# A change to a kernel

A Trainium2 kernel in raw Bass. Each change is traced through the code before it is run; then its result is given, and at the end why.

## The inputs

From the reference program:

~~~python
D_MODEL = 2048
BATCH = 1
SEQ = 512
DEPTH = 2
DEC_BATCH = 8
DEC_SEQ = 1
PAST_LEN = 512
PAGE_SIZE = 128
N_META = 16
NORM_EPS = 1e-6
POOL_WIDTH = D_MODEL // 2
POOL_WINDOWS = (2, 4, 8, 16)
POOL_GROUP = POOL_WIDTH // len(POOL_WINDOWS)
POOL_CTX = max(POOL_WINDOWS) - 1
ATTN_WIDTH = D_MODEL // 2
DA_HEADS = 8
DA_VDIM = ATTN_WIDTH // DA_HEADS
DA_QKDIM = DA_VDIM // 2
DA_SCALE = DA_QKDIM ** -0.5
ROT_DIM = DA_QKDIM // 4
ROPE_THETA = 500000.0
LAMBDA_INIT = 0.8 - 0.6 * math.exp(-0.3 * 0)
Q_BLOCK = 128
EVEN_SPLITS = [POOL_WIDTH, 2 * POOL_WIDTH, 2 * POOL_WIDTH + ATTN_WIDTH,
               2 * POOL_WIDTH + 2 * ATTN_WIDTH, 2 * POOL_WIDTH + 3 * ATTN_WIDTH]
EVEN_IN = 2 * POOL_WIDTH + 4 * ATTN_WIDTH
GLA_HEADS = 4
GLA_KW = D_MODEL // 2
GLA_VW = D_MODEL
GLA_KDIM = GLA_KW // GLA_HEADS
GLA_VDIM = GLA_VW // GLA_HEADS
GLA_RANK = 16
GLA_TAU = 16.0
GLA_CHUNK = 64
ODD_SPLITS = [GLA_KW, 2 * GLA_KW, 2 * GLA_KW + GLA_VW, 2 * GLA_KW + 2 * GLA_VW]
~~~

The reference program's inputs, by name, type and shape:

~~~text
x_prompt: float32 [1, 512, 2048]
x_sample: float32 [8, 1, 2048]
cache_k: float32 [40, 128, 8, 128]
cache_v: float32 [40, 128, 8, 128]
state_pool: float32 [8, 15, 1024]
state_gla: float32 [8, 4, 256, 512]
page_table: int32 [8, 4]
meta_tokens: float32 [16, 2048]
pre_norm_0: float32 [2048]
post_norm_0: float32 [2048]
w_in_0: float32 [2048, 6144]
pool_w_0: float32 [4, 256, 256]
pool_scale_0: float32 [1024]
lambda_q1_0: float32 [64]
lambda_k1_0: float32 [64]
lambda_q2_0: float32 [64]
lambda_k2_0: float32 [64]
subln_0: float32 [128]
w_out_0: float32 [2048, 2048]
pre_norm_1: float32 [2048]
post_norm_1: float32 [2048]
w_in_1: float32 [2048, 6160]
gla_wa2_1: float32 [16, 1024]
gla_ba_1: float32 [1024]
gla_norm_1: float32 [512]
w_out_1: float32 [2048, 2048]
~~~

## The kernel

This version passes the check below. Parts that the changes do not touch are left out, as marked.

~~~python
from contextlib import ExitStack
import numpy as np
import concourse.bass as bass
from concourse import mybir
F32 = mybir.dt.float32
F32R = mybir.dt.float32r
I32 = mybir.dt.int32
ALU = mybir.AluOpType
ACT = mybir.ActivationFunctionType
AX = mybir.AxisListType
P = 128
D = 2048
KT = D // P
HC = KT // 2
META, SEQ, NB = 16, 512, 8
TP = META + SEQ
T = TP + NB
TH = T // 2
TT = 4
TAIL = TP - TT * P
TB = T - TT * P
EPS = 1e-6
NH, PAIRS = 8, 4
# ... lines 24 to 26 left out
CTX = 15
GH, GK, GV, RANK, TAU = 4, 256, 512, 16, 16.0
SUB = 32
PRE0, POST0, PRE1, POST1, PSC, BA, GN, SUBG, SUBG8 = 0, 16, 32, 48, 64, 72, 80, 84, 85
# ... lines 31 to 38 left out
    def __init__(self, sem, phases, by=1):
        self.sem, self.by, self.start, self.names, start = sem, by, {}, {}, 0
# ... lines 41 to 46 left out
    def before(self, phase, name, i=0):
# ... lines 48 to 54 left out
PAIR_TILES = ["qA", "kA", "qB", "kB", "vA", "gA", "vB", "gB", "u0", "u1", "p0", "p1"]
# ... lines 56 to 80 left out
ATTN = [f"{t}A" for t in range(5)] + ["0B", "1B", "s"] + [f"{t}B" for t in range(2, 5)]
SCORES = [x for x in ATTN if x != "s"]
N_OUT0 = len(PAIR_TILES) * PAIRS
# ... lines 84 to 89 stand in the diff
def constants():
    ident = np.eye(P)
    causal = np.where(np.arange(P)[None, :] <= np.arange(P)[:, None], 0.0, -1e30)
    rot = np.zeros((P, P))
    rows = np.arange(P) % 64
    for r in range(P):
        if rows[r] < 8:
            rot[r + 8, r] = -1.0
        elif rows[r] < 16:
            rot[r - 8, r] = 1.0
    pos = np.concatenate([np.arange(TP), np.full(NB, 512)]).astype(np.float64)
    inv = 500000.0 ** (-(np.arange(8) * 2.0) / 16)
    ang = pos[None, :] * inv[rows % 8][:, None]
    on = (rows < 16)[:, None]
    cos, sin = np.where(on, np.cos(ang), 1.0), np.where(on, np.sin(ang), 0.0)
    tail = np.zeros((P, 16 + 16 + 2 + 16 + 2))
    for m in range(2):
        for t in range(TAIL):
            r = TAIL * m + t
            tail[r, t] = 1.0
            tail[r, 16:32] = np.where(np.arange(TAIL) <= t, 0.0, -1e30)
            tail[r, 32 + m] = 1.0
# ... lines 112 to 118 stand in the diff
    lower = (np.arange(P)[:, None] <= np.arange(P)[None, :]).astype(float)
    fold = (np.arange(P)[:, None] % 32 == np.arange(NB)[None, :]).astype(float)
    lower = np.concatenate([lower, fold], 1)
    return [np.ascontiguousarray(a, dtype=np.float32) for a in (both, first, lower)]
def build(nc, A, O, n_both, n_first, n_second):
    y_prompt, y_sample, k_prompt, v_prompt, pool_prompt, gla_prompt, k_sample, v_sample, pool_sample, gla_sample = O
    ctx = ExitStack()
    with ctx:
        def sb(name, shape, dt=F32, where=ctx):
            return where.enter_context(nc.sbuf_tensor(name, shape, dt))
        def sem(name):
            return ctx.enter_context(nc.semaphore(name))
        h_dram = nc.dram_tensor("h_residual", [2, KT, P, T], F32, kind="Internal").ap()
        q_dram = nc.dram_tensor("q_sample_rows", [PAIRS, NB, 2 * P], F32, kind="Internal").ap()
        sn_dram = nc.dram_tensor("new_key_scores", [PAIRS, NB, 4], F32, kind="Internal").ap()
        vs_dram = nc.dram_tensor("v_sample_rows", [GH, NB, GV], F32, kind="Internal").ap()
        xhi = sb("xhi", [P, KT, T], F32R)
        xlo = sb("xlo", [P, KT, T], F32R)
        mix = sb("mix", [P, KT, T])
        wraw = sb("wraw", [P, 2, HC, P])
        whi = sb("whi", [P, 4, HC, P], F32R)
        wlo = sb("wlo", [P, 4, HC, P], F32R)
        both = sb("both", [P, n_both])
        cols = sb("cols", [P, 96])
        rstd = sb("rstd", [P, 2, TH])
# ... lines 144 to 150 stand in the diff
        proj = [ctx.enter_context(nc.psum_tensor(f"proj{i}", [P, 2, 512], F32)) for i in range(2)]
        score = ctx.enter_context(nc.psum_tensor("score", [P, 1024], F32))
        scratch = [ctx.enter_context(nc.psum_tensor(f"scratch{i}", [P, 512], F32)) for i in range(2)]
        banks = [proj[0][:, 0, :], proj[0][:, 1, :], proj[1][:, 0, :], proj[1][:, 1, :],
# ... lines 155 to 157 left out
        s_xin = [sem(f"s_xin{i}") for i in range(5)]
        s_xt = sem("s_xt")
        s_xd, s_xa = sem("s_xd"), sem("s_xa")
# ... lines 161 to 166 stand in the diff
        s_ss, s_rstd = sem("s_ss"), sem("s_rstd")
        s_hst, s_hld = sem("s_hst"), sem("s_hld")
        s_yt, s_hn = sem("s_yt"), sem("s_hn")
# ... lines 170 to 243 left out
        stage = ExitStack()
# ... lines 245 to 247 left out
        stage = ExitStack()
        sb0 = lambda name, shape, dt=F32: sb(name, shape, dt, stage)
        first = sb0("first", [P, n_first])
# ... lines 251 to 287 left out
        stage = ExitStack()
# ... lines 289 to 293 left out
        stage = ExitStack()
# ... lines 295 to 316 left out
        sst = [sb1(f"sst{i}", [P, 2, GV]) for i in range(2)]
        vb = [sb1(f"vb{i}", [P, GV]) for i in range(2)]
        stage.close()
# ... lines 320 to 325 stand in the diff
        def wchunk(w, col, kc, width=P):
            return w[kc * HC * P:(kc + 1) * HC * P, bass.ds(col, width)].rearrange("(k p) n -> p k n", p=P)
        def pair_col(i, g):
# ... lines 329 to 334 left out
        def y_buffer(i):
            i %= 15
            return wraw[:, i // 2, 4 * (i % 2):4 * (i % 2) + 4, :] if i < 4 else ybuf[:, i - 4]
        def pieces(i):
            two = [(scratch[0][:], scratch[1][:]), (proj[1][:, 0, :], proj[1][:, 1, :]),
                   (proj[0][:, 0, :], proj[0][:, 1, :]), (score[:, 0:512], score[:, 512:1024])]
            return two[i % 4]
        block = ctx.enter_context(nc.Block())
        @block.sync
        def _(sp):
# ... lines 345 to 350 stand in the diff
            sp.dma_start(xin[0][0:META, :], mt).then_inc(s_xin[0], 16)
            sp.dma_start(xin[0][META:P, :], xp[0:P - META, :]).then_inc(s_xin[0], 16)
            sp.dma_start(xin[4][0:TAIL, :], xp[SEQ - TAIL:SEQ, :]).then_inc(s_xin[4], 16)
            sp.dma_start(xin[4][TAIL:TB, :], xs).then_inc(s_xin[4], 16)
# ... lines 355 to 360 left out
            sp.wait_ge(s_xa, 6)
            sp.wait_ge(s_tok, 5)
            sp.wait_ge(s_cols, 1)
            sp.dma_start(first[:], A["first"]).then_inc(s_c0, 16)
            sp.dma_start(pages[:], A["page_table"].rearrange("b (o n) -> o (b n)", o=1)).then_inc(s_c0, 16)
            for i, name in enumerate(("lambda_q1_0", "lambda_k1_0", "lambda_q2_0", "lambda_k2_0")):
                sp.dma_start(lam4[:, i, :], A[name].rearrange("(o n) -> o n", o=1).to_broadcast([P, 64])).then_inc(s_c0, 16)
            ck = A["cache_k"].rearrange("n p h e -> n p (h e)")
            cv = A["cache_v"].rearrange("n p h e -> n p (h e)")
            def pair(g, skip=0):
# ... lines 371 to 373 left out
                def fetch(cache, b, ready, src=None):
                    src = src or pages_of(cache, b)
                    sp.wait_ge(*ready)
                    for pg in range(NPG):
                        sp.dma_start(kv[b % KB][:, pg, :], src[pg]).then_inc(s_kv[b % KB], 16)
                def fetch_q(b):
                    sp.dma_start(qb[b % KB][:], q_dram[bass.ds(g, 1), b, :].to_broadcast([P, 2 * P])).then_inc(s_qb[b % KB], 16)
                for c in range(skip, 24):
# ... lines 382 to 400 left out
                    if skip and c == 5:
                        sp.dma_start(h_dram[0].rearrange("k p t -> p k t"), mix[:]).then_inc(s_hst, 16)
                    if c == 13:
                        dst = sn_dram[bass.ds(g, 1)].rearrange("o b c -> (o b) c")
                        sp.wait_ge(s_snr, g + 2)
                        sp.dma_start(dst, small2[TAIL:TB, 0:4]).then_inc(s_sns, 16)
                    if c == 14:
                        src = sn_dram[bass.ds(g, 1)].rearrange("o b (c e) -> (o b c) e", e=1)
                        sp.wait_ge(s_sns, g * 16 + 16)
                        sp.dma_start(small2[0:4 * NB, 40:41], src).then_inc(s_sn, 16)
# ... lines 411 to 421 left out
            def head(s):
                for c in range(24):
                    load(N_HEAD + c // 2 + 12 * s, c % 2, w_in1, head_col(c // 2, s))
                    if c == 2:
                        sp.wait_ge(s_hn, KT)
                        src = A["gla_wa2_1"][:, bass.ds((s + 1) * GK - GK, GK)]
                        sp.wait_ge(*freed_back("head", "G11", s))
                        sp.dma_start(wa2[:], src).then_inc(s_wa2, 16)
# ... lines 430 to 434 left out
            for i in range(20):
# ... lines 436 to 443 left out
                else:
                    sp.dma_start(yp[SEQ - TAIL:SEQ, f], cut(0, TAIL)).then_inc(s_yout[i < 5], 16)
                    sp.dma_start(ys[:, f], cut(TAIL, TB)).then_inc(s_yout[i < 5], 16)
# ... lines 447 to 451 left out
        def _(pool):
            def lo(c, slot, width=P):
                kc = slot % 2
                pool.wait_ge(s_hi, c + 1)
                pool.tensor_tensor(wlo[:, slot, :, 0:width], wraw[:, kc, :, 0:width],
                                   whi[:, slot, :, 0:width].bitcast(F32), ALU.subtract).then_inc(s_lo, 1)
# ... lines 458 to 464 left out
            pool.sem_inc(s_lo, 2)
# ... lines 466 to 472 left out
            def out_proj(r, n0, i, par, last=False, narrow=False):
                n, slot = n0 + 2 * i + par, (2 * (n0 + par) + 2) % 4
# ... lines 475 to 497 left out
            for par in range(2):
                out_proj(3, N_OUT1, 0, par)
            with pool.Fori(1, KT // 2 - 1) as i:
                for par in range(2):
                    out_proj(3, N_OUT1, i, par)
            out_proj(3, N_OUT1, KT // 2 - 1, 0)
            out_proj(3, N_OUT1, KT // 2 - 1, 1, last=True)
        @block.scalar
        def _(act):
            chain = Chain(s_a, act)
            def split(n, kc, par, width=P):
# ... lines 509 to 514 stand in the diff
                act.activation(sq_of[j] if src.shape[1] == T else (tz, te)[j][:], src, ACT.Square).then_inc(s_sq, 1)
            def finish_rms(r):
                act.wait_ge(s_ss, r + 1)
                chain.link(act.activation(rstd[:], score2[:, :, 0:TH], ACT.Ln, scale=1.0 / D, bias=eps))
                act.activation(rstd[:], rstd[:], ACT.Exp, scale=-0.5).then_inc(s_rstd, 1)
            act.preload_act_table_set("natural_log_exp_and_others")
            for name, r, n in (("pre_norm_0", PRE0, 16), ("post_norm_0", POST0, 16), ("pre_norm_1", PRE1, 16),
# ... lines 522 to 525 left out
            act.sem_inc(s_tile, 2)
            act.sem_inc(s_fa, 2)
            for s_credit in (s_kout, s_qk, s_snr, *s_vout, s_uout, exp_done.sem, *s_sout, s_gout):
                act.sem_inc(s_credit, 1)
            squares = [x[:].rearrange("p k t -> p (k t)")[:, a:a + D] for x, a in ((xhi, 0), (xhi, D), (xhi, 2 * D), (xhi, 3 * D), (xlo, 0))]
            for i in range(1, 20, 2):
# ... lines 532 to 536 left out
                if i < 12:
                    act.wait_ge(s_xt, i + 1)
                    act.copy(mix[:, 4 * kq:4 * kq + 4, tt * P:tt * P + w],
                             banks[i % 8].rearrange("p (k t) -> p k t", k=4)[:, :, 0:w]).then_inc(s_xa, 1)
# ... lines 541 to 543 left out
            act.wait_ge(s_xa, 6)
            act.wait_ge(s_cols, 1)
            for k in range(KT):
                act.activation(xhi[:, k, :], mix[:, k, :], ACT.Copy, scale=cols[:, PRE0 + k:PRE0 + k + 1]).then_inc(s_xhi, 1)
# ... lines 548 to 555 left out
            def sigmoid(phase, name, n, i):
                act.wait_ge(s_evac, n + 3)
# ... lines 558 to 560 left out
            def x_hi(stage, a, b):
                for i in range(a, b):
                    k = X_ORDER[stage][i]
                    if i == 0:
                        act.wait_ge(s_tile, (N_OUT0 if stage == "out0" else N_OUT1) + 2)
                        act.wait_ge(*(free_d.at("pair", "PO11", PAIRS - 2) if stage == "out0" else (s_head, GH - 1)))
# ... lines 567 to 574 left out
                    act.activation(xhi[:, k, :], mix[:, k, :], ACT.Copy).then_inc(s_xhi, 1)
            def pair(g, last=False):
                n0 = 12 * g
                def k_rows(hb):
# ... lines 579 to 581 left out
                    act.copy(ktok[:], bank_of("pair", "KT0" + x)[:].rearrange("p (t e) -> p t e", t=TT)).then_inc(s_fa, 1)
# ... lines 583 to 585 left out
                    act.copy(qk_tok[0:TB, :, hb, :], bank_of("pair", "KT1" + x)[0:TB, 0:2 * P].rearrange("p (a e) -> p a e", a=2)).then_inc(s_fa, 1)
# ... lines 587 to 589 left out
                    act.dma_start(k_sample[:, 0, bass.ds(h, 1), :].rearrange("b o e -> b (o e)"), qk_tok[TAIL:TB, 1, hb, :]).then_inc(s_qk, 16)
                    act.dma_start(q_dram[bass.ds(g, 1), :, hb * P:(hb + 1) * P].rearrange("o b e -> (o b) e"), qk_tok[TAIL:TB, 0, hb, :]).then_inc(s_qk, 16)
                def v_rows(hb):
# ... lines 593 to 595 left out
                    act.copy(vtok[hb][:, 0:TT, :], bank_of("pair", "VT0" + x)[:].rearrange("p (t e) -> p t e", t=TT)).then_inc(s_fa, 1)
                    act.wait_ge(*full.at("pair", "VT1" + x, g))
                    act.copy(vtok[hb][0:TB, TT, :], bank_of("pair", "VT1" + x)[0:TB, 0:P]).then_inc(s_fa, 1)
# ... lines 599 to 601 left out
                    act.dma_start(v_sample[:, 0, bass.ds(h, 1), :].rearrange("b o e -> b (o e)"), vtok[hb][TAIL:TB, TT, :]).then_inc(s_vout[hb], 16)
# ... lines 603 to 616 left out
                def o_rstd(hb):
                    x, half = "AB"[hb], TP // 2
                    for a in range(2):
                        act.wait_ge(*full.at("pair", f"SS{a}{x}", g))
                        act.activation(pd[:, a * half:(a + 1) * half], bank_of("pair", f"SS{a}{x}")[:, 0:half], ACT.Ln,
                                       scale=1.0 / P, bias=eps).then_inc(s_fa, 1)
                    act.wait_ge(*free_a.at("pair", f"SS1{x}", g))
# ... lines 624 to 630 stand in the diff
                        act.dma_start(pw[:], A["pool_w_0"][bass.ds(g, 1)].rearrange("o (c p) d -> p (o c) d", p=P)).then_inc(s_pw, 16)
                    if s == 5: k_rows(0)
                    if s == 9: k_rows(1)
# ... lines 634 to 646 left out
                    if s == 21:
                        act.wait_ge(*full.at("pair", "UT", g))
                        act.wait_ge(s_uout, 32 * g + 1)
                        act.copy(utok[0:TB, :], bank_of("pair", "UT")[0:TB, 0:256]).then_inc(s_fa, 1)
                        act.wait_ge(*free_a.at("pair", "UT", g))
                        act.dma_start(pool_prompt[0, :, bass.ds(g * 256, 256)], utok[1:TAIL, :]).then_inc(s_uout, 16)
                        act.dma_start(pool_sample[:, CTX - 1, bass.ds(g * 256, 256)], utok[TAIL:TB, :]).then_inc(s_uout, 16)
# ... lines 654 to 670 left out
                if last:
                    x_hi("out0", 2, 5)
# ... lines 673 to 677 left out
            pair(PAIRS - 1, last=True)
            x_hi("out0", 5, KT)
            for s_out, n in ((s_kout, 32), (s_qk, 96), (s_vout[0], 48), (s_vout[1], 48), (s_uout, 32)):
# ... lines 681 to 691 stand in the diff
                with act.Fori(1, KT // 2 - 1) as i:
                    for par in range(2):
                        out_proj(r, n0, i, par)
                out_proj(r, n0, KT // 2 - 1, 0)
                out_proj(r, n0, KT // 2 - 1, 1, last=not narrow, narrow=narrow)
# ... lines 697 to 699 left out
            out_stage(1, N_OUT0, True)
            split(N_HEAD, 0, 1)
            split(N_HEAD, 1, 1)
            finish_rms(1)
            for k in range(KT):
                act.wait_ge(s_hn, k + 1)
                act.dma_start(h_dram[1, k], mix[:, k, :]).then_inc(s_hst, 16)
                act.activation(xhi[:, k, :], mix[:, k, :], ACT.Copy, scale=cols[:, PRE1 + k:PRE1 + k + 1]).then_inc(s_xhi, 1)
# ... lines 708 to 711 left out
            def head(s, last_head=False):
# ... lines 713 to 734 left out
                def o_rows(c):
                    c0, w = c * P, P if c < TT else TAIL
                    act.wait_ge(*full.at("head", f"OC{c}", s))
                    act.copy(og[:, :, c0:c0 + w], bank_of("head", f"OC{c}")[:, 0:4 * w].rearrange("p (v t) -> p v t", v=4)).then_inc(s_fa, 1)
                def v_rows(j):
                    act.wait_ge(*full.at("head", f"VT0{j}", s))
                    act.copy(gv[:, 0:TT, j * P:(j + 1) * P], bank_of("head", f"VT0{j}")[:].rearrange("p (t e) -> p t e", t=TT)).then_inc(s_fa, 1)
                    act.wait_ge(*full.at("head", f"VT1{j}", s))
                    act.copy(gv[0:TB, TT, j * P:(j + 1) * P], bank_of("head", f"VT1{j}")[0:TB, 0:P]).then_inc(s_fa, 1)
                def fetch_s(b):
# ... lines 745 to 748 left out
                    act.dma_start(vb[i][:], vs_dram[bass.ds(s, 1), b, :].to_broadcast([P, GV])).then_inc(s_vb[i], 16)
# ... lines 750 to 755 left out
                def store_s(b):
                    i = b % 2
                    act.wait_ge(s_snew, 8 * s + b + 1)
# ... lines 759 to 764 stand in the diff
                    if c == 4:
                        act.wait_ge(s_refs, s + 1)
                        act.activation(elast[:], lastr[:], ACT.Exp)
                        act.activation(eg[:], gb[:, :, TP:T], ACT.Exp, scale=1.0 / TAU).then_inc(s_last, 1)
                    if c in (2, 4, 6, 8): v_rows((c - 2) // 2)
                    if c == 9:
                        act.wait_ge(*free_a.at("head", "VT13", s))
                        act.dma_start(vs_dram[bass.ds(s, 1)].rearrange("o b v -> (o b) v"), gv[TAIL:TB, TT, :]).then_inc(s_vs, 16)
# ... lines 773 to 835 left out
            def turned_h(i):
                w = P if i % 5 < TT else TB
# ... lines 838 to 840 left out
                act.copy(y_buffer(i)[0:w], pieces(i)[1][0:w].rearrange("p (k e) -> p k e", k=4)).then_inc(s_hc, 1)
# ... lines 842 to 848 left out
        @block.tensor
        def _(pe):
            def matmul(out, lhsT, rhs, start=True, stop=True):
# ... lines 852 to 870 stand in the diff
                pe.wait_ge(s_evac, n + 1)
                for i, kt in enumerate(X_ORDER[stage]):
                    kc, k = kt // HC, kt % HC
# ... lines 874 to 887 stand in the diff
                    matmul(score2[:, a, 0:TH], ones, acc[:, a * TH:(a + 1) * TH], stop=False)
                pe.wait_ge(s_sq, KT * r)
                for a in range(2):
                    last = matmul(score2[:, a, 0:TH], ones, te[:, a, :], start=False)
                last.then_inc(s_ss, 1)
                pe.wait_ge(s_ss, r + 1)
                pe.sem_inc(s_acc, 1)
            pe.wait_ge(s_const, 16)
            for i in range(20):
                tt, kq = TILE_ORDER[i // 4], i % 4
                w = P if tt < TT else TB
# ... lines 899 to 904 left out
                if i >= 8:
                    pe.wait_ge((s_xd, s_xa)[i % 2], (i - 8) // 2 + 1)
# ... lines 907 to 914 left out
            def pair(g):
# ... lines 916 to 926 left out
                def run(op):
# ... lines 928 to 950 left out
                    if kind in ("RQ", "RK"):
                        a = int(op[2])
                        pe.wait_ge(s_c0, 96)
                        pe.wait_ge(s_evac, n0 + 2 * hb + (kind == "RK") + 3)
# ... lines 955 to 964 left out
                    elif kind == "VT":
                        pe.wait_ge(s_evac, n0 + 4 + 2 * hb + 3)
# ... lines 967 to 993 left out
                    elif kind == "SS":
                        a, half = int(op[2]), TP // 2
# ... lines 996 to 1003 left out
                    elif op == "UT":
                        pe.wait_ge(s_evac, n0 + 9 + 3)
# ... lines 1006 to 1059 left out
            def out_proj(n0, stage):
                first_tile(n0, n0 % 2, stage)
                for n in range(n0 + 1, n0 + KT):
                    for kc in range(2):
# ... lines 1064 to 1069 stand in the diff
            pe.wait_ge(*free_d.before("head", BY_DVE["head"][0], 0))
            pe.wait_ge(s_lo, 2 * N_LR + 4)
            for k in range(KT):
                pe.wait_ge(s_sq, KT + k + 1)
                for a in range(2):
                    last = matmul(score2[:, a, 0:TH], ones, (tz, te)[k % 2][:, a, :], start=k == 0, stop=k == KT - 1)
                last.then_inc(s_acc, 1)
                pe.wait_ge(s_x, X_SPLIT["in1"] + k + 1)
                w = (k // HC, k % HC)
                for a in range(2):
                    x, out = slice(a * TH, (a + 1) * TH), scratch[a][0:RANK, 0:TH]
                    matmul(out, wlo[:, w[0], w[1], 0:RANK], xhi[:, k, x], start=k == 0, stop=False)
                    matmul(out, whi[:, w[0], w[1], 0:RANK], xlo[:, k, x], start=False, stop=False)
                    lr = matmul(out, whi[:, w[0], w[1], 0:RANK], xhi[:, k, x], start=False, stop=k == KT - 1)
                if k == KT - 1:
                    lr.then_inc(s_tile, 1)
# ... lines 1086 to 1095 stand in the diff
            def head(s):
                n0 = N_HEAD + 12 * s
                def job(name):
# ... lines 1099 to 1107 left out
                def run(op):
# ... lines 1109 to 1125 left out
                    elif kind == "VT":
                        j = int(op[3])
                        pe.wait_ge(s_evac, n0 + j + 3)
# ... lines 1129 to 1201 left out
            for i in range(2):
                if i == 1:
                    pe.wait_ge(s_evac, N_OUT1 + KT + 1)
# ... lines 1205 to 1207 left out
            for i in range(20):
                if i in (2, 15):
                    pe.wait_ge(s_evac, N_OUT1 + KT + 2)
# ... lines 1211 to 1218 left out
                turned(pieces(i)[0], i, mix).then_inc(s_fT, 1)
        @block.vector
        def _(dve):
            chain = Chain(s_vc, dve)
# ... lines 1223 to 1229 stand in the diff
                    dve.scalar_tensor_tensor(out=dst, in0=src, scalar=scale, in1=rstd[:], op0=ALU.mult, op1=ALU.mult).then_inc(s_evac, 1)
                dve.wait_ge(s_evac, n + 3)
            def x_lo(stage, a, b, scale_col=None):
                for i in range(a, b):
                    k = X_ORDER[stage][i]
                    dve.wait_ge(s_xhi, X_SPLIT[stage] + i + 1)
                    if scale_col is None:
                        dve.tensor_tensor(xlo[:, k, :], mix[:, k, :], xhi[:, k, :].bitcast(F32), ALU.subtract).then_inc(s_x, 1)
# ... lines 1238 to 1244 stand in the diff
            dve.sem_inc(s_init, 1)
            for i in list(range(0, 12, 2)) + list(range(12, 20)):
                tt, kq = TILE_ORDER[i // 4], i % 4
                w = P if tt < TT else TB
                dve.wait_ge(s_xt, i + 1)
                dve.tensor_copy(mix[:, 4 * kq:4 * kq + 4, tt * P:tt * P + w],
                                banks[i % 8].rearrange("p (k t) -> p k t", k=4)[:, :, 0:w]).then_inc(s_xd, 1)
                if i == 4:
                    dve.wait_ge(s_v, 1)
                    link(dve.tensor_copy(cols[:, 0:85], banks[7][:, 0:85]))
                    dve.tensor_scalar(cols[:, SUBG8:SUBG8 + 1], cols[:, SUBG:SUBG + 1], 1.0 - LAM_INIT, None, ALU.mult).then_inc(s_cols, 1)
                    dve.wait_ge(s_cols, 1)
            x_lo("in0", 0, 12, PRE0)
# ... lines 1258 to 1260 left out
            dve.wait_ge(s_tok, 6)
            for tt in range(TT + 1):
                w = P if tt < TT else TB
# ... lines 1264 to 1269 stand in the diff
            dve.tensor_copy(rstd[:], score2[:, :, 0:TH]).then_inc(s_rstd, 1)
            dve.memset(qblk[:], 0.0)
            dve.memset(pds[:], 0.0)
            dve.memset(ub[:, :, 0:META], 0.0)
            dve.wait_ge(s_lam, 2)
            link(dve.tensor_tensor(lam[:, 0:1], lam[:, 6:7], lam[:, 7:8], ALU.subtract))
            link(dve.tensor_scalar(lam[:, 1:2], lam[:, 0:1], LAM_INIT, -1.0, ALU.add, ALU.mult))
# ... lines 1277 to 1280 left out
            def pair(g):
                n0 = 12 * g
                os = small[:, 32:48]
                def gate(name, dst):
                    dve.wait_ge(*sigmoid_ready.at("pair", name, g))
                    link(dve.tensor_tensor(dst, tzf, tef, ALU.mult))
                def rope_start(n, dst):
                    evac(n, n % 2, tz[:])
                    link(dve.tensor_tensor(dst[:], tzf, cos, ALU.mult))
                def rope_end(op, x, dst):
                    for a in range(2):
                        c = slice(a * TH, (a + 1) * TH)
                        dve.wait_ge(*full.at("pair", f"{op}{a}{x}", g))
                        dve.tensor_tensor(te[:, a, :], bank_of("pair", f"{op}{a}{x}")[:, 0:TH], sin[:, c], ALU.mult).then_inc(s_fd, 1)
# ... lines 1295 to 1324 left out
                def probs_out(t, hb):
                    x, buf = "AB"[hb], pdT[(5 * hb + t) % 2]
                    dve.wait_ge(*full.at("pair", f"PT{t}{x}", g))
                    src = bank_of("pair", f"PT{t}{x}")
                    if t < TT:
                        dve.tensor_copy(buf[:, 0:(t + 1) * P], src[:, 0:(t + 1) * P]).then_inc(s_fd, 1)
                    else:
                        dve.tensor_copy(buf[:, 0:TT * TAIL], src[:, 0:TT * TAIL])
                        dve.tensor_copy(buf[0:TAIL, TT * TAIL:(TT + 1) * TAIL], src[0:TAIL, TT * TAIL:(TT + 1) * TAIL]).then_inc(s_fd, 1)
# ... lines 1334 to 1352 left out
                def own_key_scores():
# ... lines 1354 to 1356 left out
                    dve.tensor_reduce(small2[0:TB, 0:4], tef[0:TB, 0:2 * P].rearrange("p (m d) -> p m d", d=64), AX.X, ALU.add).then_inc(s_snr, 1)
                def pooled_rows():
                    w = 2 << g
                    dve.wait_ge(*full.at("pair", "SG", g))
                    src = bank_of("pair", "SG")[:, 0:2 * NB * CTX].rearrange("p (b r) -> p b r", r=CTX)
                    dve.tensor_reduce(small[:, 16:32], src[:, :, CTX - (w - 1):CTX], AX.X, ALU.add).then_inc(s_fd, 1)
                def window_means():
                    w = 2 << g
                    dve.wait_ge(*full.at("pair", "UT", g))
                    for j in range(2):
                        u = ub[:, j, 0:META + TP]
                        src, x = u, 1
                        for step in range(g + 1):
                            dst = win[step % 2]
# ... lines 1371 to 1373 left out
                            src, x = dst, 2 * x
# ... lines 1375 to 1409 left out
                def sample_values():
                    dve.wait_ge(*full.at("pair", "W", g))
                    src = bank_of("pair", "W").rearrange("p (i n) -> p i n", i=2)
# ... lines 1413 to 1428 left out
                for s in range(24):
# ... lines 1430 to 1479 left out
                    if s == 22:
                        value_rows(1)
                        gate("p0", mix[:, 2 * g, :])
                        pooled_out(0)
                    if s == 23:
                        last_pair = g == PAIRS - 1
                        if last_pair:
                            x_lo("out0", 0, 2)
                        sample_values()
                        if last_pair:
                            x_lo("out0", 2, 4)
                        mix_head(1)
                        sample_mix()
                        if last_pair:
                            dve.sem_inc(s_mix, 1)
                        gate("p1", mix[:, 2 * g + 1, :])
                        pooled_out(1)
# ... lines 1497 to 1502 stand in the diff
                        k = 2 * i + par
# ... lines 1504 to 1510 stand in the diff
            def add_residual(r, k):
                dve.wait_ge(s_yt, r * KT + k + 1)
                dve.wait_ge(s_hld, 16 * r + 16)
                dve.tensor_tensor(mix[:, k, :], mix[:, k, :], hbuf[:, k, :], ALU.add).then_inc(s_hn, 1)
            out_stage(1, N_OUT0, POST0)
            dve.wait_ge(s_rstd, 2)
            dve.sem_inc(s_evac, 1)
            for k in range(KT + 2):
                if k < KT:
                    scaled(0, k)
                if 1 <= k <= KT:
# ... lines 1522 to 1527 stand in the diff
            dve.wait_ge(s_tile, N_LR + 3)
            for a in range(2):
                dve.tensor_tensor(lrT[:, a * TH:(a + 1) * TH], scratch[a][0:RANK, 0:TH], rstd[0:RANK, a, :], ALU.mult).then_inc(s_lr, 1)
            dve.wait_ge(s_c1, 16)
            dve.wait_ge(s_hst, 16 + 16 * KT)
            def head(s, last_head=False):
                n0 = N_HEAD + 12 * s
                def two(buf, j):
                    return buf[:, j, :].rearrange("p (a t) -> p a t", a=2)
                def gate(v):
                    dve.wait_ge(*sigmoid_ready.at("head", f"g{v}", s))
                    link(dve.tensor_tensor(tile_at(mix, 4 * s + v), tzf, tef, ALU.mult))
                def decay_logits(j):
# ... lines 1541 to 1545 left out
                    dve.sem_inc(s_zg, 1)
# ... lines 1547 to 1564 left out
                def distances(c):
# ... lines 1566 to 1569 left out
                    else:
                        x = gb[:, :, TT * P:TP]
                        dve.tensor_tensor(eq[:, :, 0:TAIL], x, x[:, :, 7:8].to_broadcast([P, 2, TAIL]), ALU.subtract).then_inc(dq_ready.sem, 1)
# ... lines 1573 to 1586 left out
                def masked(c):
                    w = P if c < TT else TAIL
                    src = bank_of("head", f"SK{c}")
# ... lines 1590 to 1594 left out
                    dve.tensor_copy(kd[0:w, :], src[0:w, P:3 * P]).then_inc(s_fd, 1)
                def update(c):
                    for j in range(2):
                        dve.wait_ge(*full.at("head", f"SU{c}{j}", s))
                        src = bank_of("head", f"SU{c}{j}")
                        if c == 0:
                            dve.tensor_copy(state[:, j, :], src[:]).then_inc(s_fd, 1)
# ... lines 1602 to 1612 left out
                for c in range(24):
                    tile, done_tile = c // 2, c % 2 == 1
                    kind = HEAD_TILES[tile]
                    if done_tile:
                        par = (1 + tile) % 2
# ... lines 1618 to 1677 left out
                for v in range(4):
                    link(dve.scalar_tensor_tensor(out=og[:, v, :], in0=og[:, v, :], scalar=cols[:, GN + v:GN + v + 1], in1=r, op0=ALU.mult, op1=ALU.mult))
                    m = tile_at(mix, 4 * s + v)
                    last = dve.tensor_tensor(m, m, og[:, v, :], ALU.mult)
                    if v < 3:
                        link(last)
                        if last_head:
                            dve.sem_inc(s_mix, 1)
                            x_lo("out1", 7 + v, 8 + v)
# ... lines 1687 to 1689 left out
                chain.enter(s, HEAD_LINKS)
                head(s)
                chain.leave(GH - 1)
# ... lines 1693 to 1698 stand in the diff
            for i in range(20):
                tt = i % 5
                w = P if tt < TT else TB
# ... lines 1702 to 1727 left out
~~~

## The check

Each version is built for the chip and then run in the instruction-level simulator with its race detector on. The run must end, and the outputs must be finite and agree with the reference within bounds. A version can fail by a data race, a semaphore race, a deadlock, NaN or inf, wrong values, a read of memory that it has not written, or a refusal by the build. The simulator fills memory that was never written with NaN and refuses most reads of bytes that still belong to an earlier tile.

## Change 1, to the kernel above

~~~diff
--- before.py
+++ after.py
@@ -84,6 +84,11 @@
 N_LR = N_OUT0 + KT
 N_HEAD = N_LR + 1
 N_OUT1 = N_HEAD + len(HEAD_TILES) * GH
+FIRST_TILES = (0, N_OUT0, N_OUT1)
+def tail_count(n):
+    return n + 1 if isinstance(n, int) and n < N_LR else n
+def raw_halves_after(n):
+    return 1 + (4 if n + 1 == N_LR else 2 if n + 1 in FIRST_TILES else 0)
 X_SPLIT = {"in0": 0, "out0": KT, "in1": 2 * KT, "out1": 3 * KT}
 X_ORDER = {"in0": list(range(KT)), "out0": [0, 1, 2, 3, 4, 5, 8, 9, 10, 11, 12, 13, 6, 14, 15, 7],
            "in1": list(range(KT)), "out1": list(range(KT))}
@@ -112,7 +117,8 @@
     for r in range(4 * NB):
         tail[r, 34 + r // 2] = 1.0
         tail[r, 50 + r % 2] = 1.0
-    both = np.concatenate([ident, np.ones((P, P))], 1)
+    stack = (np.arange(P)[:, None] % 32 == np.arange(TB)[None, :]).astype(float)
+    both = np.concatenate([ident, np.ones((P, P)), stack], 1)
     first = np.concatenate([causal, rot, cos, sin, tail], 1)
     count = np.stack([1.0 / np.minimum(w, np.arange(16) + 1) for w in (2, 4, 8, 16)]).reshape(1, 64)
     first = np.concatenate([first, np.repeat(count, P, 0)], 1)
@@ -144,7 +150,9 @@
         tz = sb("tz", [P, 2, TH])
         te = sb("te", [P, 2, TH])
         stat = sb("stat", [P, 32])
-        ident, ones = both[:, 0:P], both[:, P:2 * P]
+        xtail = sb("xtail", [P, KT, TB])
+        parts = sb("parts", [P, P])
+        ident, ones, stack = both[:, 0:P], both[:, P:2 * P], both[:, 2 * P:2 * P + TB]
         tzf = tz[:].rearrange("p a t -> p (a t)")
         tef = te[:].rearrange("p a t -> p (a t)")
         rstdf = rstd[:].rearrange("p a t -> p (a t)")
@@ -161,6 +169,8 @@
         s_raw = [sem("s_raw0"), sem("s_raw1")]
         s_hi, s_lo = sem("s_hi"), sem("s_lo")
         s_tile = sem("s_tile")
+        s_xtail, s_rawread = sem("s_xtail"), sem("s_rawread")
+        s_parts, s_pcopy = sem("s_parts"), sem("s_pcopy")
         s_evac = sem("s_evac")
         s_xhi, s_x = sem("s_xhi"), sem("s_x")
         s_sq, s_acc = sem("s_sq"), sem("s_acc")
@@ -320,6 +330,10 @@
         w_in0, w_out0, w_in1, w_out1 = A["w_in_0"], A["w_out_0"], A["w_in_1"], A["w_out_1"]
         eps, one = stat[:, 0:1], stat[:, 1:2]
         score2 = score[:].rearrange("p (b n) -> p b n", b=2)
+        def tile_out(par):
+            return proj[par][:].rearrange("p b n -> p (b n)")[:, 0:T].rearrange("p (a t) -> p a t", a=2)
+        def parts_of(par):
+            return proj[par][:, 1, P:2 * P]
         sq_of = [tzf, tef]
         def tile_at(buf, i, a=0, b=T):
             return buf[:, bass.ds(i, 1), a:b].rearrange("p o t -> p (o t)")
@@ -345,6 +359,7 @@
             def load(n, kc, w, col, width=P):
                 src = wchunk(w, col, kc, width)
                 sp.wait_ge(s_lo, 2 * n + kc + 1)
+                sp.wait_ge(s_rawread, 2 * n + kc + 1)
                 sp.dma_start(wraw[:, kc, :, 0:width], src).then_inc(s_raw[kc], 16)
             xp, xs, mt = A["x_prompt"][0], A["x_sample"].rearrange("b s d -> (b s) d"), A["meta_tokens"]
             sp.dma_start(both[:], A["both"]).then_inc(s_const, 16)
@@ -509,6 +524,9 @@
                 act.wait_ge(s_raw[kc], n * 16 + 16)
                 act.wait_ge(s_tile, n + 1)
                 act.activation(whi[:, 2 * par + kc, :, 0:width], wraw[:, kc, :, 0:width], ACT.Copy).then_inc(s_hi, 1)
+            def copy_parts(count, par):
+                act.wait_ge(s_parts, count)
+                act.copy(parts[:], parts_of(par)).then_inc(s_pcopy, 1)
             def square(r, j, k, src, ready=None):
                 if not (isinstance(k, int) and r == 1 and k < 2):
                     act.wait_ge(s_acc, (r - 1) * KT + k - 1)
@@ -624,7 +642,11 @@
                     act.activation(pd[:, 0:TP], pd[:, 0:TP], ACT.Exp, scale=-0.5).then_inc(ro_ready.sem, 1)
                 for s in range(24):
                     tile = (s + 2) // 2
+                    if s % 2 == 0 and s:
+                        copy_parts(n0 + s // 2 + 1, (s // 2) % 2)
                     split(n0 + tile, s % 2, tile % 2)
+                    if s == 0:
+                        copy_parts(n0 + 1, 0)
                     if s == 3:
                         act.wait_ge(*free_d.before("pair", BY_DVE["pair"][0], g))
                         act.dma_start(spool[:], A["state_pool"][:, :, bass.ds(g * 256, 256)].rearrange("b r c -> (b r) c")).then_inc(s_sg, 16)
@@ -681,11 +703,16 @@
                 act.wait_ge(s_out, n * PAIRS + 1)
             def out_proj(r, n0, i, par, last=False, narrow=False):
                 n = n0 + 2 * i + par
+                first = par == 0 and isinstance(i, int) and i == 0
+                if not first:
+                    copy_parts(n0 - (n0 > N_LR) + 2 * i + par + 1, (n0 + par) % 2)
                 if not last:
                     for kc in range(2):
                         split(n + 1, kc, (n0 + par + 1) % 2, RANK if narrow else P)
+                if first:
+                    copy_parts(n0 - (n0 > N_LR) + 1, n0 % 2)
                 act.wait_ge(s_tile, n + 3)
-                square(r, par, 2 * i + par, proj[(n0 + par) % 2][:, :, 0:TH])
+                square(r, par, 2 * i + par, tile_out((n0 + par) % 2))
             def out_stage(r, n0, narrow):
                 for par in range(2):
                     out_proj(r, n0, 0, par)
@@ -759,6 +786,8 @@
                     act.dma_start(gla_sample[b, bass.ds(s, 1)].rearrange("o (j p) v -> p (o j) v", p=P), sst[i][:]).then_inc(s_sout[i], 16)
                 for c in range(24):
                     tile = (c + 2) // 2
+                    if c % 2 == 0:
+                        copy_parts(n0 + c // 2, (1 + c // 2) % 2)
                     split(n0 + tile, c % 2, (tile + 1) % 2)
                     if c == 2: decay_logs(0)
                     if c == 3: decay_logs(1)
@@ -852,19 +881,48 @@
                 return pe.matmul(out, lhsT, rhs, start=start, stop=stop, skip_group_check=True)
             def transpose(out, x):
                 return pe.transpose(out, x, ident[0:x.shape[0], 0:x.shape[0]])
+            MAIN = slice(0, TT * P)
+            def products(out, slot, k, kt, x, start, stop):
+                matmul(out, wlo[:, slot, k, :], xhi[:, kt, x], start=start, stop=False)
+                matmul(out, whi[:, slot, k, :], xlo[:, kt, x], start=False, stop=False)
+                return matmul(out, whi[:, slot, k, :], xhi[:, kt, x], start=False, stop=stop)
+            def tail_parts(par, kc, weights, start=True, stop=True):
+                for k in range(HC):
+                    kt, j = kc * HC + k, k % 4
+                    last = matmul(parts_of(par)[32 * j:32 * j + TB, :], xtail[:, kt, :], weights[:, k, :],
+                                  start=start and kt < 4, stop=stop and kt >= KT - 4)
+                return last
+            def tail_from_raw(n, par):
+                for kc in range(2):
+                    pe.wait_ge(s_raw[kc], n * 16 + 16)
+                    last = tail_parts(par, kc, wraw[:, kc])
+                    if kc == 0:
+                        last.then_inc(s_rawread, 1)
+                last.then_inc(s_rawread, raw_halves_after(n))
+                pe.wait_ge(s_rawread, 2 * n + 3 + raw_halves_after(n))
+                pe.sem_inc(s_parts, 1)
+            def tail_sum(n, par):
+                pe.wait_ge(s_pcopy, tail_count(n) if n < N_LR else n)
+                return matmul(proj[par][:, 1, 0:TB], parts[:], stack)
             def chunk(n, par, kc):
                 if kc == 0:
                     pe.wait_ge(s_evac, n + 1)
+                else:
+                    pe.wait_ge(s_evac, n + 2)
+                    tail_sum(n, par)
+                    if n + 1 not in FIRST_TILES and n + 1 != N_LR:
+                        tail_from_raw(n + 1, 1 - par)
                 pe.wait_ge(s_lo, 2 * n + kc + 3)
-                slot = 2 * par + kc
-                for a in range(2):
-                    for k in range(HC):
-                        x = slice(a * TH, (a + 1) * TH)
-                        kt = kc * HC + k
-                        out = proj[par][:, a, 0:TH]
-                        matmul(out, wlo[:, slot, k, :], xhi[:, kt, x], start=kt == 0, stop=False)
-                        matmul(out, whi[:, slot, k, :], xlo[:, kt, x], start=False, stop=False)
-                        last = matmul(out, whi[:, slot, k, :], xhi[:, kt, x], start=False, stop=kt == KT - 1)
+                for k in range(HC):
+                    kt = kc * HC + k
+                    last = products(proj[par][:, 0, :], 2 * par + kc, k, kt, MAIN, kt == 0, kt == KT - 1)
+                    if kc == 0 and k == 1:
+                        if n - 1 in FIRST_TILES:
+                            tail_sum(n - 1, 1 - par).then_inc(s_tile, 1)
+                        if n - 1 in FIRST_TILES or n - 1 == N_HEAD:
+                            if n - 1 == N_HEAD:
+                                pe.wait_ge(s_xtail, 3)
+                            tail_from_raw(n, par)
                 if kc == 1:
                     last.then_inc(s_tile, 1)
             def first_tile(n, par, stage):
@@ -874,14 +932,12 @@
                     if k == 0:
                         pe.wait_ge(s_lo, 2 * n + kc + 3)
                     pe.wait_ge(s_x, X_SPLIT[stage] + i + 1)
-                    slot = 2 * par + kc
-                    for a in range(2):
-                        x = slice(a * TH, (a + 1) * TH)
-                        out = proj[par][:, a, 0:TH]
-                        matmul(out, wlo[:, slot, k, :], xhi[:, kt, x], start=i == 0, stop=False)
-                        matmul(out, whi[:, slot, k, :], xlo[:, kt, x], start=False, stop=False)
-                        last = matmul(out, whi[:, slot, k, :], xhi[:, kt, x], start=False, stop=i == KT - 1)
-                last.then_inc(s_tile, 1)
+                    products(proj[par][:, 0, :], 2 * par + kc, k, kt, MAIN, i == 0, i == KT - 1)
+                pe.wait_ge(s_xtail, {"in0": 1, "out0": 2, "out1": 4}[stage])
+                for half, weights in enumerate((whi, wlo)):
+                    for kc in range(2):
+                        last = tail_parts(par, kc, weights[:, 2 * par + kc].bitcast(F32), half == 0, half == 1)
+                last.then_inc(s_parts, 1)
             def sum_squares(r):
                 pe.wait_ge(s_acc, KT * r - 1)
                 for a in range(2):
@@ -1064,6 +1120,7 @@
                         chunk(n, n % 2, kc)
             out_proj(N_OUT0, "out0")
             sum_squares(1)
+            pe.sem_inc(s_parts, 1)
             pe.wait_ge(s_rstd, 2)
             pe.wait_ge(s_evac, N_HEAD + 1)
             pe.wait_ge(*free_a.before("head", BY_ACT["head"][0], 0))
@@ -1086,10 +1143,8 @@
                 if w[1] == 0:
                     pe.wait_ge(s_lo, 2 * N_HEAD + w[0] + 3)
                 for a in range(2):
-                    x, out = slice(a * TH, (a + 1) * TH), proj[1][:, a, 0:TH]
-                    matmul(out, wlo[:, 2 + w[0], w[1], :], xhi[:, k, x], start=k == 0, stop=False)
-                    matmul(out, whi[:, 2 + w[0], w[1], :], xlo[:, k, x], start=False, stop=False)
-                    last = matmul(out, whi[:, 2 + w[0], w[1], :], xhi[:, k, x], start=False, stop=k == KT - 1)
+                    x, out = ((MAIN, proj[1][:, 0, :]), (slice(TT * P, T), proj[1][:, 1, 0:TB]))[a]
+                    last = products(out, 2 + w[0], w[1], k, x, k == 0, k == KT - 1)
             last.then_inc(s_tile, 1)
             pe.wait_ge(s_acc, 2 * KT)
             pe.sem_inc(s_ss, 1)
@@ -1223,7 +1278,7 @@
             link = chain.link
             def evac(n, par, dst, scale=None):
                 dve.wait_ge(s_tile, n + 3)
-                src = proj[par][:, :, 0:TH]
+                src = tile_out(par)
                 if scale is None:
                     dve.tensor_tensor(dst, src, rstd[:], ALU.mult).then_inc(s_evac, 1)
                 else:
@@ -1238,7 +1293,14 @@
                     else:
                         dve.scalar_tensor_tensor(out=xlo[:, k, :], in0=mix[:, k, :], scalar=cols[:, scale_col + k:scale_col + k + 1],
                                                  in1=xhi[:, k, :].bitcast(F32), op0=ALU.mult, op1=ALU.subtract).then_inc(s_x, 1)
+            def x_tail(gain=None):
+                src = mix[:, :, TT * P:T]
+                if gain is None:
+                    dve.tensor_copy(xtail[:], src).then_inc(s_xtail, 1)
+                else:
+                    dve.tensor_tensor(xtail[:], src, cols[:, gain:gain + KT][:, :, None].to_broadcast([P, KT, TB]), ALU.mult).then_inc(s_xtail, 1)
             dve.sem_inc(s_evac, 2)
+            dve.sem_inc(s_rawread, 4)
             dve.sem_inc(s_fd, 2)
             dve.memset(stat[:, 1:], 1.0)
             link(dve.memset(stat[:, 0:1], EPS))
@@ -1264,6 +1326,10 @@
                 last = dve.tensor_scalar(tzf[:, tt * P:tt * P + w], ident[:, 0:w], stat[:, 8 + tt:9 + tt], None, ALU.mult)
             last.then_inc(s_diag, 1)
             x_lo("in0", 12, KT, PRE0)
+            dve.wait_ge(s_xa, 6)
+            dve.memset(parts_of(0), 0.0)
+            dve.memset(parts_of(1), 0.0)
+            x_tail(PRE0)
             dve.tensor_copy(maskr[:, 0, :], ident)
             dve.tensor_copy(maskr[:, 1, :], causal).then_inc(s_maskr, 1)
             dve.wait_ge(s_ss, 1)
@@ -1497,6 +1563,7 @@
             for g in range(PAIRS):
                 pair(g)
             x_lo("out0", 4, KT)
+            x_tail()
             def out_stage(r, n0, post):
                 with dve.Fori(0, KT // 2) as i:
                     for par in range(2):
@@ -1504,7 +1571,7 @@
                         dst = tile_at(mix, k).rearrange("p (a t) -> p a t", a=2)
                         gain = cols[:, bass.ds(2 * i + (post + par), 1)]
                         dve.wait_ge(s_sq, 2 * i + ((r - 1) * KT + par + 1))
-                        dve.tensor_scalar(dst, proj[(n0 + par) % 2][:, :, 0:TH], gain, None, ALU.mult).then_inc(s_evac, 1)
+                        dve.tensor_scalar(dst, tile_out((n0 + par) % 2), gain, None, ALU.mult).then_inc(s_evac, 1)
                 dve.wait_ge(s_evac, n0 + KT + 2)
             def scaled(r, k):
                 dve.tensor_tensor(mix[:, k, :], mix[:, k, :], rstdf, ALU.mult).then_inc(s_yt, 1)
@@ -1522,6 +1589,7 @@
                     add_residual(0, k - 1)
                 if k >= 2:
                     x_lo("in1", k - 2, k - 1, PRE1)
+            x_tail(PRE1)
             dve.wait_ge(s_rstd, 3)
             dve.memset(st[:], 0.0)
             link(dve.memset(qd[:], 0.0))
@@ -1693,6 +1761,7 @@
             head(GH - 1, last_head=True)
             dve.sem_inc(s_mix, 1)
             x_lo("out1", 10, KT)
+            x_tail()
             dve.memset(score[:, 0:5], 0.0).then_inc(s_zero, 1)
             out_stage(3, N_OUT1, POST1)
             dve.wait_ge(s_rstd, 4)
~~~

### Trace

1. The hunks, in order.
   - Constants: `FIRST_TILES`, `tail_count`, `raw_halves_after`.
   - `both` gains `stack`, 24 columns.
   - SBUF: `xtail` [128,16,24] and `parts` [128,128].
   - Semaphores `s_xtail`, `s_rawread`, `s_parts`, `s_pcopy`.
   - Views: `tile_out` is 536 contiguous PSUM columns (bank 0 whole, bank 1 0:24). `parts_of` is bank 1 columns 128:256.
   - sync: `load` also waits `s_rawread`.
   - ACT: `copy_parts` in pair, out_proj and head; `square` reads `tile_out`.
   - PE: `products`, `tail_parts`, `tail_from_raw`, `tail_sum`; new `chunk` and `first_tile`; an extra `s_parts` increment; N_HEAD is split 512+24.
   - DVE: evacuations read `tile_out`; `x_tail` four times; memsets of `parts_of`; 4 credits on `s_rawread`.

2. Numbers: T=536, TP=528, TB=24, N_OUT0=48, N_LR=64, N_HEAD=65, N_OUT1=161. Growth per partition is 1536+512+96=2144 bytes. Much of the allocation is left out, so the total cannot be formed.

3. Arithmetic. `tail_parts` puts xtailᵀ·W for k-tile kt into partitions 32j..32j+23, j=kt%4. `start` holds only for kt<4, the first matmul in each quadrant. The Trainium skill's PSUM page says `first_mm` clears the bits of a bank per quadrant, so the four groups are independent. `tail_sum` computes partsᵀ·stack, where row r feeds column r%32, so the four quadrants add up. Rows 24..31 get no matmul data; the two DVE memsets write them before `s_xtail` reaches 1, and `first_tile` waits for that. The stack rows there are 0, and 0·0 is finite. The `tail_sum` matmul clears bits in the same bank, but the parts group has ended and been copied.
   The first tile uses `whi` and then `wlo` bitcast to F32, which sum to the raw weight. The second half has start False and accumulates. Values agree.

4. Legality. Main matmuls have 512 fp32 columns, one bank. Tail outputs start at partitions 0/32/64/96 with M=24. `tile_out` is read by DVE and ACT across a bank boundary; the Trainium skill's advanced details allow reading several PSUM banks with one instruction. Legal.

5. `s_rawread`. Credits are 4: load(0) needs 1, 2 and load(1) needs 3, 4; tile 0 is not read raw. Tile 1 kc0 gives 5 (=2·1+3) and its last gives 6, matching load(2) at 5, 6. Tile 47 adds 1, then 3: 94+6=100, so load(49,1) at 100 may go, since tile 48 is not read raw. Tile 63 adds 5: 126+8=134, which admits load(66,1) at 2·66+2=134. Tile 66 kc0 then gives 135=2·66+3. Tile 160 gives 326, and load(162,1) needs 326. All agree.

6. `s_parts` and `s_pcopy`. Tiles 0..63 give 64; the lone `pe.sem_inc(s_parts, 1)` gives 65; tile 66 gives 66. ACT pair copies n0+1 .. n0+12 with parities 0,1,..,1. The out stage at n0=48 copies 49..64. Head s=0 copies 65 (a dummy), then 66..76; head s=1 starts at 77 with parity 1. The out stage at 161 begins with 161-1+1=161 at parity 1. `tail_sum` waits n+1 below N_LR and n above, the same numbers.
   Would a register-valued n make `tail_count` return n, one short? The printed PE `pair(g)` and `head(s)` have no last-iteration argument, while `n + 1 in FIRST_TILES` must hold at 47 and 160; that fits Python integers. The calling lines are left out, so this stays a residual risk.

7. Is `parts` overwritten while `tail_sum(n)` reads it? The copy for n+1 waits for `s_parts`, raised after `tail_from_raw(n+1)`, which follows `tail_sum(n)`. The `pe.sem_inc` comes after `pe.wait_ge(s_rawread, ...)`, a completion of the last matmul, and matmuls complete in program order by the skill's TensorE page. Closed.

8. Is `proj[1-par]` free when `tail_from_raw(n+1, 1-par)` writes? `pe.wait_ge(s_evac, n + 2)` means tile n-1 was evacuated. In the out stages that evacuation follows `s_sq`, so ACT has read too. For tile 49, `chunk` waits evac 50, tile 47. Closed.

9. First tiles. Tile 48: ACT splits 49 (needs `s_tile` 50, tile 47 done), then copies 49. PE chunk(49,0) does two products, then `tail_sum(48)`, raising `s_tile` to 51. Next `tail_from_raw(49)` needs raw 49, whose loads need 99 and 100, both reached. DVE can evacuate 48 after the square, and chunk(49,1) gets `s_evac` 51. `tail_from_raw(50)` needs load(50,1): `s_lo` 102 is tile 49's kc1 and `s_rawread` is 102. No cycle. Tile 0 goes the same way: copy 1 at s==0 needs only split(1,0), with `s_tile` at its initial 2.

10. In steady state `tail_sum(n)` depends on the ACT step after the odd step's jobs. A job such as `k_rows(0)` at s=5 could wait for a PE job placed after chunk(3,1), which waits for the copy at s=6. The PE placement of `KT0A` is left out; the printed lines show no cycle.

11. `xtail`. x_tail(PRE0) follows x_lo's waits for all 16 `s_xhi` and the `s_xa` wait. The later three follow evacuation of tiles 47, 63 and 160, whose raw tails precede their `s_tile`. PE waits 1, 2, 3 and 4 before its reads. Mix tails are read before `out_stage` overwrites them. Closed.

12. The dummy copy: ACT reads `parts_of(1)` at count 65, while PE writes `proj[1][:,1,0:24]` for N_HEAD in the same bank. Is it ordered? `s_parts` 65 is raised before those matmuls, so it does not help. The PE increment of `s_ss` after `pe.wait_ge(s_acc, 2 * KT)` feeds the third rstd that DVE awaits, so a `finish_rms(2)` plausibly stands in ACT's omitted lines before head(0). That would put all but the k=15 matmuls before the copy: the awaited score matmul precedes the k=15 N_HEAD products. Two activations (Ln, Exp) then run before the copy, far longer than the few remaining matmuls. Bytes are disjoint (0:24 against 128:256). It is a narrow same-bank hazard, without a byte overlap.

13. Buffer release: `wraw` reload waits both `s_lo` and `s_rawread`. `whi` slots of a first tile are released by the later `s_tile` from `tail_sum`, after all reads.

14. Weighing: counts, banks and values agree in every printed place. The riskiest new access is the dummy copy of step 12, closed in bytes by `parts_of` lying at columns 128:256 and only in part by semaphores. Next are the unseen PE schedule of step 10 and the type of n. The forecast is a pass, with a PSUM bank race as the main alternative.

Verdict before the run: it passes the check (chance of passing: 62 in 100).

### Result

The version failed with a data race.

~~~text
PsumBankConflict: PSUM bank conflict (core 0): Activation READ(proj1) and the earlier PE WRITE(proj1) both use PSUM bank 3, partitions 0-31, and nothing orders them: the earlier instruction is PE instruction #5263 and engine Activation is only synchronized with PE instructions through #5251.
Prior Instruction I-11931 :  PE Matmult out=[dt.float32@proj1_set+512:[[1024, 128], [1, 24]]] in=[dt.float32r@xhi_set+8552:[[8576, 128], [1, 24]], dt.float32r@whi_set+3968:[[4096, 128], [1, 128]]] start_tensor_calc=False stop_tensor_calc=True tile_size=(128, 128) tile_position=(0, 0)  update:S[s_tile]++1
Current Instruction I-4289 : ACT TensorCopy wait:S[s_parts]>=R[Activation_tmp_4286] out=[dt.float32@parts_set:[[128, 128], [1, 128]]] in=[dt.float32@proj1_set+640:[[1024, 128], [1, 128]]]  update:S[s_pcopy]++1
~~~

## Trying a fix

Step 12 found it: #5263 is the last N_HEAD matmul, writing `proj1` columns 512:536, and the copy reads 640:768 in the same bank 3; its `s_parts` wait reaches only #5251. The dummy copy must follow that matmul and precede DVE's evacuation of the bank.

~~~diff
--- before.py
+++ after.py
@@ -1121,5 +1121,4 @@
             out_proj(N_OUT0, "out0")
             sum_squares(1)
-            pe.sem_inc(s_parts, 1)
             pe.wait_ge(s_rstd, 2)
             pe.wait_ge(s_evac, N_HEAD + 1)
@@ -1147,4 +1146,6 @@
                     last = products(out, 2 + w[0], w[1], k, x, k == 0, k == KT - 1)
             last.then_inc(s_tile, 1)
+            pe.wait_ge(s_tile, N_HEAD + 3)
+            pe.sem_inc(s_parts, 1)
             pe.wait_ge(s_acc, 2 * KT)
             pe.sem_inc(s_ss, 1)
@@ -1599,4 +1600,5 @@
             dve.wait_ge(s_c1, 16)
             dve.wait_ge(s_hst, 16 + 16 * KT)
+            dve.wait_ge(s_pcopy, N_HEAD)
             def head(s, last_head=False):
                 n0 = N_HEAD + 12 * s
~~~

`s_tile` reaches N_HEAD + 3 = 68 when the last N_HEAD matmul completes, so count 65 of `s_parts` now carries that order to ACT. DVE's wait for `s_pcopy` 65 keeps its read of bank 3 behind the copy. Totals stay the same. A deadlock needs ACT to await later DVE work before its first head copy, which is unlikely. A hidden fault in the left-out head schedule weighs more. Chance of passing: 80 in 100.

The patched version deadlocked.

~~~text
DeadlockException: Deadlock detected!
simulate(): machine quiescent with 40 timeline(s) still parked — deadlock:
  The program has branches, so an instruction said to be still to come may never run.
  Core 0: PE is stuck at I-17546 (Matmult, kernel.py:881): s_raw0 (Sem112) is 2064 and must be >= 2080. Everything found on this core that adds to it has run; SP I-2875 (DMACopy, kernel.
~~~

### A second try, on top of the first

The first fault is gone and another that it hid now shows: PE runs far beyond tile 65. Each load adds 16, so `s_raw0` at 2064 means loads 0 to 128, and 2080 asks for tile 129. The message is cut after that. With GH = 4 and twelve tiles a head, N_OUT1 is 65 + 48 = 113, not step 2's 161, and the last tile is 113 + 16 - 1 = 128. `chunk(128, 1)` calls `tail_from_raw(n + 1, 1 - par)`, because the guard `if n + 1 not in FIRST_TILES and n + 1 != N_LR:` excludes the ends at 47, 63 and 112 only. No line loads tile 129. The guard has to exclude N_OUT1 + KT too; a further load would only feed a tile that does not exist.

~~~diff
--- before.py
+++ after.py
@@ -911,5 +911,5 @@
                     pe.wait_ge(s_evac, n + 2)
                     tail_sum(n, par)
-                    if n + 1 not in FIRST_TILES and n + 1 != N_LR:
+                    if n + 1 not in FIRST_TILES and n + 1 not in (N_LR, N_OUT1 + KT):
                         tail_from_raw(n + 1, 1 - par)
                 pe.wait_ge(s_lo, 2 * n + kc + 3)
~~~

Tile 128 now runs its last products without asking for a successor. Its own raw tail belongs to `chunk(127, 1)`, which brings `s_parts` to 128, the count that the last copy and `tail_sum(128)` need. No later printed wait needs the dropped `s_rawread` or `s_parts` increments. The remaining risk is the output phase, which this version has not yet reached, and the final values. Chance of passing: 87 in 100.

The patched version passed the check.

The patched version passed, with both guards in place. It cures both faults; it was not run on a chip. `pe.wait_ge(s_tile, N_HEAD + 3)` also stands before `pe.sem_inc(s_ss, 1)`, which the first fault did not call for. "reaches only #5251" is false of the `s_parts` wait: count 65 preceded the N_HEAD products. The copy need not "precede DVE's evacuation"; either order serves.

## Why change 1 failed

The Trainium skill's PSUM page and the message give the rule: two engines must be kept apart per bank and quadrant, even at disjoint columns. Count 65 came from a bare increment issued before the N_HEAD products, so it ordered none of them. The order through #5251 came by another path, likely the third rstd. Before the change no parts copy existed there, and DVE's evacuation waits for `s_tile`.

The second rule: a wait needs a producer, so a stage that prefetches the next tile has to stop at the last one.

A chip can be harmed by the first fault: by the skill an overlap raises `PSUM_COLLISION` and status 1004, although the dummy data is never used. Whether the two overlap in time there is not run.

The trace in hindsight. Step 12 found the exact pair and even the k=15 gap, then discounted it: "a narrow same-bank hazard, without a byte overlap". Disjoint bytes do not help; the PSUM page says to guard by bank and quadrant, and the checker asks for an ordering, not a likely duration.

"Far longer than the few remaining matmuls" was also unchecked. Two activations over about 536 columns take about 1.3 to 1.5 µs by the ScalarE page. The 12 matmuls of k = 15 stream 3216 columns, about 1.3 µs at 2.4 GHz and 2.7 µs cold at one column per cycle.

Step 2's 161 is wrong, and so are the figures for tiles 160 to 162 drawn from it in steps 5, 6 and 11.

No step visited the last tile, 128, where the second run deadlocked. Step 5 should have matched each raw read with a load up to the final tile.

Step 6's type doubt is not the fault: the patched version passes with `tail_count` unchanged.

Step 14's claim that counts and banks "agree in every printed place" is therefore false on both points: the dummy copy breaks the bank rule, and the last tile asks for raw data of tile 129.

To carry over. When a copy out of PSUM is kept as a placeholder to preserve a count, check that its semaphore or another chain of waits orders it against every other engine's access to that bank and quadrant; disjoint columns or an estimated delay do not close the case. When a step fetches ahead for the next tile, check the last tile too.
